# First-layer start-up: rope tables built earlier, PSUM banks and scratch reassigned around the split adaLN modulation sums

A Trainium2 kernel in raw Bass, reviewed for correctness before it was run.

## The reference

~~~python
import jax, jax.numpy as jnp
from jax import lax
import numpy as np
D_MODEL = 1024
BATCH = 1
SEQ = 512
DEPTH = 2
HEAD_DIM = 64
A_HEADS = 8
A_KV_HEADS = 2
B_HEADS = 8
B_KV_HEADS = 2
IDX_HEADS = 8
IDX_DIM = 64
WINDOW = 128
BLOCK = 128
TOPK_MAX = 256
ROPE_THETA = 10000.0
D_FF = ((-(-8 * D_MODEL // 3)) + 255) // 256 * 256
ALPHA = (2.0 * DEPTH) ** 0.25
BETA = (8.0 * DEPTH) ** -0.25
A_Q = A_HEADS * HEAD_DIM
A_KV = A_KV_HEADS * HEAD_DIM
B_Q = B_HEADS * HEAD_DIM
B_KV = B_KV_HEADS * HEAD_DIM
I_Q = IDX_HEADS * IDX_DIM
I_K = IDX_DIM
I_W = IDX_HEADS
_PIECES = [A_Q, A_KV, A_KV, B_Q, B_KV, B_KV, I_Q, I_K]
SPLITS = [int(v) for v in np.cumsum(_PIECES)]
D_IN = SPLITS[-1] + I_W
kernel_name = "hybrid_swa_sink_dsa_deepnorm_adaln"
def layer_norm(x, g, b, eps=1e-5):
    xf = x.astype(jnp.float32)
    mu = jnp.mean(xf, -1, keepdims=True)
    var = jnp.mean(jnp.square(xf - mu), -1, keepdims=True)
    return ((xf - mu) * lax.rsqrt(var + eps) * g.astype(jnp.float32) + b.astype(jnp.float32)).astype(x.dtype)
def rms_norm(x, g, eps=1e-6):
    xf = x.astype(jnp.float32)
    ms = jnp.mean(jnp.square(xf), -1, keepdims=True)
    return (xf * lax.rsqrt(ms + eps) * g.astype(jnp.float32)).astype(x.dtype)
def rope(x, pos):
    half = x.shape[-1] // 2
    inv = ROPE_THETA ** (-jnp.arange(half, dtype=jnp.float32) / half)
    ang = pos.astype(jnp.float32)[..., None] * inv
    cos = jnp.cos(ang)[:, :, None, :]
    sin = jnp.sin(ang)[:, :, None, :]
    xf = x.astype(jnp.float32)
    x1, x2 = xf[..., :half], xf[..., half:]
    return jnp.concatenate([x1 * cos - x2 * sin, x2 * cos + x1 * sin], -1).astype(x.dtype)
def swa_with_sinks(q, k, v, sinks):
    B, S, H, D = q.shape
    KVH = k.shape[2]
    G = H // KVH
    nb = S // BLOCK
    qb = q.reshape(B, nb, BLOCK, KVH, G, D)
    kb = k.reshape(B, nb, BLOCK, KVH, D)
    vb = v.reshape(B, nb, BLOCK, KVH, D)
    pad = jnp.zeros_like(kb[:, :1])
    kk = jnp.concatenate([jnp.concatenate([pad, kb[:, :-1]], 1), kb], axis=2)
    vv = jnp.concatenate([jnp.concatenate([pad, vb[:, :-1]], 1), vb], axis=2)
    s = jnp.einsum('bnqhgd,bnkhd->bnhgqk', qb, kk).astype(jnp.float32) * (D ** -0.5)
    qi = jnp.arange(BLOCK)[:, None]
    kj = jnp.arange(2 * BLOCK)[None, :]
    delta = BLOCK + qi - kj
    band = (delta >= 0) & (delta < WINDOW)
    has_prev = (jnp.arange(nb) > 0)[:, None, None] | (kj >= BLOCK)[None]
    mask = band[None] & has_prev
    s = jnp.where(mask[None, :, None, None], s, -jnp.inf)
    sink = jnp.broadcast_to(sinks.astype(jnp.float32).reshape(1, 1, KVH, G, 1, 1), s.shape[:-1] + (1,))
    p = jax.nn.softmax(jnp.concatenate([s, sink], -1), axis=-1)[..., :-1].astype(v.dtype)
    o = jnp.einsum('bnhgqk,bnkhd->bnqhgd', p, vv)
    return o.reshape(B, S, H * D)
def dsa_sparse_attention(q, k, v, qi, ki, wi):
    B, S, H, D = q.shape
    KVH = k.shape[2]
    G = H // KVH
    nb = S // BLOCK
    topk = min(TOPK_MAX, S // 4)
    w_scaled = wi.astype(jnp.float32) * (IDX_HEADS ** -0.5 * IDX_DIM ** -0.5)
    bidx = jnp.arange(B)[:, None, None]
    key_pos = jnp.arange(S)
    def to_blocks(a):
        return a.reshape((B, nb, BLOCK) + a.shape[2:]).swapaxes(0, 1)
    def one_block(args):
        qb, qib, wb, n = args
        t = n * BLOCK + jnp.arange(BLOCK)
        rel = jax.nn.relu(jnp.einsum('bqhd,bsd->bqhs', qib, ki).astype(jnp.float32))
        score = jnp.einsum('bqhs,bqh->bqs', rel, wb)
        causal = key_pos[None, :] <= t[:, None]
        score = jnp.where(causal[None], score, -jnp.inf)
        _, sel = lax.top_k(score, topk)
        ks = k[bidx, sel]
        vs = v[bidx, sel]
        qg = qb.reshape(B, BLOCK, KVH, G, D)
        s = jnp.einsum('bqhgd,bqnhd->bqhgn', qg, ks).astype(jnp.float32) * (D ** -0.5)
        valid = (sel <= t[None, :, None])[:, :, None, None, :]
        s = jnp.where(valid, s, -jnp.inf)
        p = jax.nn.softmax(s, axis=-1).astype(v.dtype)
        o = jnp.einsum('bqhgn,bqnhd->bqhgd', p, vs)
        return o.reshape(B, BLOCK, H * D)
    out = lax.map(one_block, (to_blocks(q), to_blocks(qi), to_blocks(w_scaled), jnp.arange(nb)))
    return out.swapaxes(0, 1).reshape(B, S, H * D)
def hybrid_mixer(h, pos, w_in, sinks, g_a, g_b, w_o):
    B, S, _ = h.shape
    proj = h @ w_in
    qa, ka, va, qb, kb, vb, qi, ki, wi = jnp.split(proj, SPLITS, axis=-1)
    def heads(a, n):
        return a.reshape(B, S, n, -1)
    qa = rope(heads(qa, A_HEADS), pos)
    ka = rope(heads(ka, A_KV_HEADS), pos)
    va = heads(va, A_KV_HEADS)
    qb = rope(heads(qb, B_HEADS), pos)
    kb = rope(heads(kb, B_KV_HEADS), pos)
    vb = heads(vb, B_KV_HEADS)
    qi = rope(heads(qi, IDX_HEADS), pos)
    ki = rope(ki[:, :, None, :], pos)[:, :, 0, :]
    ya = swa_with_sinks(qa, ka, va, sinks)
    yb = dsa_sparse_attention(qb, kb, vb, qi, ki, wi)
    y = jnp.concatenate([rms_norm(ya, g_a), rms_norm(yb, g_b)], -1)
    return y @ w_o
def swiglu(h, w_gate, w_up, w_down):
    return (jax.nn.silu(h @ w_gate) * (h @ w_up)) @ w_down
def setup_inputs(seed: int = 0) -> dict:
    key = jax.random.key(seed)
    ks = jax.random.split(key, 20)
    f32 = jnp.float32
    nrm = lambda k, shape, s: jax.random.normal(k, shape, f32) * s
    x = nrm(ks[0], (BATCH, SEQ, D_MODEL), 1.0)
    c = nrm(ks[1], (BATCH, D_MODEL), 1.0)
    offset = jax.random.randint(ks[2], (BATCH, 1), 0, 1024, dtype=jnp.int32)
    positions = offset + jnp.arange(SEQ, dtype=jnp.int32)[None, :]
    w_ada = nrm(ks[3], (DEPTH, D_MODEL, 6 * D_MODEL), 0.5 * D_MODEL ** -0.5)
    b_ada = nrm(ks[4], (DEPTH, 6 * D_MODEL), 0.01)
    col_scale = np.ones((D_IN,), np.float32)
    col_scale[SPLITS[1]:SPLITS[2]] = BETA
    col_scale[SPLITS[4]:SPLITS[5]] = BETA
    w_in = nrm(ks[5], (DEPTH, D_MODEL, D_IN), D_MODEL ** -0.5) * jnp.asarray(col_scale)
    attn_sinks = nrm(ks[6], (DEPTH, A_HEADS), 1.0)
    g_a = 1.0 + nrm(ks[7], (DEPTH, A_Q), 0.02)
    g_b = 1.0 + nrm(ks[8], (DEPTH, B_Q), 0.02)
    w_o = nrm(ks[9], (DEPTH, A_Q + B_Q, D_MODEL), BETA * (A_Q + B_Q) ** -0.5)
    ln1_g = 1.0 + nrm(ks[10], (DEPTH, D_MODEL), 0.02)
    ln1_b = nrm(ks[11], (DEPTH, D_MODEL), 0.02)
    w_gate = nrm(ks[12], (DEPTH, D_MODEL, D_FF), D_MODEL ** -0.5)
    w_up = nrm(ks[13], (DEPTH, D_MODEL, D_FF), D_MODEL ** -0.5)
    w_down = nrm(ks[14], (DEPTH, D_FF, D_MODEL), BETA * D_FF ** -0.5)
    ln2_g = 1.0 + nrm(ks[15], (DEPTH, D_MODEL), 0.02)
    ln2_b = nrm(ks[16], (DEPTH, D_MODEL), 0.02)
    return {"x": x, "c": c, "positions": positions, "w_ada": w_ada, "b_ada": b_ada,
            "w_in": w_in, "attn_sinks": attn_sinks, "g_a": g_a, "g_b": g_b, "w_o": w_o,
            "ln1_g": ln1_g, "ln1_b": ln1_b, "w_gate": w_gate, "w_up": w_up, "w_down": w_down,
            "ln2_g": ln2_g, "ln2_b": ln2_b}
def reference(x, c, positions, w_ada, b_ada, w_in, attn_sinks, g_a, g_b, w_o,
              ln1_g, ln1_b, w_gate, w_up, w_down, ln2_g, ln2_b):
    c_act = jax.nn.silu(c)
    for l in range(DEPTH):
        mod = (c_act @ w_ada[l] + b_ada[l])[:, None, :]
        sh1, sc1, gt1, sh2, sc2, gt2 = jnp.split(mod, 6, axis=-1)
        h = x * (1.0 + sc1) + sh1
        y = hybrid_mixer(h, positions, w_in[l], attn_sinks[l], g_a[l], g_b[l], w_o[l])
        x = layer_norm(ALPHA * x + (1.0 + gt1) * y, ln1_g[l], ln1_b[l])
        h = x * (1.0 + sc2) + sh2
        y = swiglu(h, w_gate[l], w_up[l], w_down[l])
        x = layer_norm(ALPHA * x + (1.0 + gt2) * y, ln2_g[l], ln2_b[l])
    return x
_drawn_inputs = setup_inputs
def setup_inputs(seed=0):
    import zlib
    import numpy as np
    out = dict(_drawn_inputs(seed))
    spreads = {}
    factors = {'attn_sinks': 4.013, 'g_a': 6.032, 'g_b': 5.72}
    for name, (base, spread) in spreads.items():
        noise = np.random.default_rng([zlib.crc32(name.encode()), seed]).standard_normal(out[name].shape)
        drawn = base * np.exp(spread * noise) if base else spread * noise
        out[name] = __import__('jax').numpy.asarray(drawn.astype(out[name].dtype))
    for name, factor in factors.items():
        out[name] = (out[name] * factor).astype(out[name].dtype)
    return out
~~~

## The kernel before

This version passed the check below.

Parts that the change does not touch are left out, as marked.

~~~python
from contextlib import ExitStack
import numpy as np
import concourse.bass as bass
from concourse import mybir
F32 = mybir.dt.float32
F32R = mybir.dt.float32r
I32 = mybir.dt.int32
ALU = mybir.AluOpType
ACT = mybir.ActivationFunctionType
P = 128
D_MODEL, SEQ, DEPTH = 1024, 512, 2
HD = 64
HEADS = 8
KV_HEADS = 2
PAIRS = HEADS // KV_HEADS
TOPK = min(256, SEQ // 4)
D_FF = ((-(-8 * D_MODEL // 3)) + 255) // 256 * 256
ALPHA = (2.0 * DEPTH) ** 0.25
LN_EPS, RMS_EPS = 1e-5, 1e-6
ROPE_THETA = 10000.0
T = SEQ // P
KD = D_MODEL // P
HALF = D_MODEL // 2
FC = D_FF // P
FG = (12, FC - 12)
PW = 1024
CW = (512, 328, 512, 256, 512)
CK = (2, 2, 2, 4, 2)
CP = tuple(KD // k for k in CK)
C0P = tuple(sum(CP[:c]) for c in range(5))
WO_P = sum(CP)
GU_P = (WO_P + 8, WO_P + 8 + 2 * FG[0] + FG[0])
DN_P = (GU_P[0] + 2 * FG[0], GU_P[1] + 2 * FG[1])
NP = DN_P[1] + FG[1]
RING = 4
assert NP % RING == 0 and NP == 92 and D_MODEL == 1024 and SEQ == 512
PHASES = [(C0P[c], CP[c]) for c in range(5)] + [(WO_P, 4), (WO_P + 4, 4)]
# ... lines 38 to 40 left out
BANKS = {0: 0, 1: 4, 2: 0, 3: 0, WO0: 0, WO1: 4, DN00: 0, DN01: 4, DN10: 4, DN11: 0}
GU_BANK = (4, 0)
UNITS = [("A", t) for t in range(T)] + [("B", 0), ("B", 1), ("B", 3), ("B", 2)]
IDX_TILES = (3, 2, 1)
WO0_ORDER = (0, 3, 1, 2)
SC_AT = (None, 0, 256, 640)
SC_W = 1152
P_RING = 4
QB_BANK = 5
QB_FREE = 40
PAIRS_FROM = 48
PT_RING = 4
DVE_HEADS = (3, 7)
LAG_T, LAG_V = 3, 5
LAG_NORM, LAG_ROOT, LAG_SCALE, LAG_Y, LAG_SPLIT = 6, 7, 8, 11, 12
QB_FRONT = 3
QB_STEPS = (None,) * QB_FRONT + (1,) + tuple(4 + 5 * n // 2 for n in range((T - 1) * CP[4]))
ROPE_AT = tuple(QB_STEPS[CP[4] * t + CP[4] - 1] + 2 for t in range(T))
QB_AT = (9, 21, 30, 45)
ASIDE_AT = (12, 18, 24, 30)
ASIDE_FROM = 3 * KD + 4
WO_AT = (42, 47, 52, 57)
GATE_AT = 63
GAIN_AT = (39, 44, 49, 54, 58, 60, 62, 64)
AFFINE_AT = (4, 8, 18, 28)
EARLY_ROUNDS = 2
INDEX_ROUNDS = 3
ROUNDS_AT = {1: [5 * n // 2 for n in range(TOPK // 8 - EARLY_ROUNDS)],
             2: [8, 12, 16, 19, 24, 26, 29] + [39, 41, 43, 46, 48, 50, 52],
             3: [1 + 13 * n // 4 for n in range(TOPK // 8 - EARLY_ROUNDS - INDEX_ROUNDS)]}
ROUND_TILES = {i: [t for t in IDX_TILES if i in ROUNDS_AT[t]] for i in range(64)}
MASKS_AT = {36: (1,), 41: (3,), 54: (2,)}
SH1, SC1, SH2, SC2, GT1, GT2 = range(6)
ADA_ORDER = ((0, SH1), (0, SC1), (0, SH2), (0, GT1), (0, SC2), (1, SH1), (1, SC1), (1, SH2), (1, SC2),
             (0, GT2), (1, GT1), (1, GT2))
ADA_COLUMNS = 8
SUM_FIRST = ((1, 3, 6), (8, 9, 11))
VECTOR_FIRST = ((0, 2, 4, 5, 7), (10, 12, 13, 14, 15))
MOD_WIDE = (P, 64)
KE = 4
KH = KE // 2
EARLY = KE * P
LATE = slice(EARLY, D_MODEL)
TAKEN = -3.3e38
CUT = -3.1e38
NEG = -1.0e38
# ... lines 87 to 90 left out
def build_trunk(nc, x, c_col, positions, inv_freq, weights, w_ada, b_ada, b_gate, ln_col, ln_row, sinks, g_col, out):
    with ExitStack() as ctx:
        def sb(name, shape, dt=F32, on=ctx):
            return on.enter_context(nc.sbuf_tensor(name, shape, dt))
        def sem(name):
            return ctx.enter_context(nc.semaphore(name))
        bank = [ctx.enter_context(nc.psum_tensor(f"bank{i}", [P, 512], F32)) for i in range(8)]
# ... lines 98 to 224 left out
        ada_used = sem("ada_used")
        ada_half = sem("ada_half")
        ada_scaled = sem("ada_scaled")
        ada_summed = sem("ada_summed")
        mod_taken = sem("mod_taken")
        late_taken = sem("late_taken")
        early_reduced = sem("early_reduced")
        early_taken = sem("early_taken")
        late_sum = sem("late_sum")
        late_coef = sem("late_coef")
        late_transposed = sem("late_transposed")
        late_scaled_dve = sem("late_scaled_dve")
        late_scaled_act = sem("late_scaled_act")
        late_hi = sem("late_hi")
        late_lo = sem("late_lo")
        mod_reduced = sem("mod_reduced")
        gate_in = [sem("gate_in0"), sem("gate_in1")]
        gt_spread = sem("gt_spread")
        gt_taken = sem("gt_taken")
        dve_step = sem("dve_step")
        rope_angle = sem("rope_angle")
        rope_table = sem("rope_table")
        def mod_column(g, k, n):
            b, at = (2 + k // 4, (k % 4) * P) if g == 0 else (6, k * 64)
            return bank[b][:, at:at + n]
        def late_column(g, k, n):
            at = (KE * g + k - KE) * 64
            return bank[4][:, at:at + n]
        def late_bank(k):
            return bank[KE + (k + 1 - KE) % 4]
        def columns_to(g):
            return sum(v not in (GT1, GT2) for _, v in ADA_ORDER[:g + 1])
        def acc_of(g):
            return g % 2 if g < 5 else int(g not in (9, 11))
        def converted(l, p):
            return l * NP + p + 1
        def used(l, p):
            return RING + l * NP + p + 1
        def gained(p):
            l, j = p // NP, (p % NP - WO_P) % 4
# ... lines 265 to 323 left out
        def rope_views(c, t):
# ... lines 325 to 327 left out
            return heads, [a.rearrange("p (h d) -> p h d", h=heads)
                           for a in (v, parts[:, 0:heads * HD], parts[:, 512:512 + heads * HD])]
        def rotate(engine, c, t, src=None):
            heads, (v, a, b) = rope_views(c, t)
            if src is not None:
# ... lines 333 to 343 left out
        def _(sp):
# ... lines 345 to 357 left out
            for n in range(2 * KD):
                sp.dma_start(first_ada[n][:, LATE], w_ada[n // KD, n % KD][:, LATE]).then_inc(ada_late_in[n], 16)
            load_w(2)
            load_w(3)
# ... lines 362 to 372 left out
        def _(pool):
# ... lines 374 to 387 left out
            def rope(l, c, t):
# ... lines 389 to 391 left out
                if at_roped(l, c, t) > 1:
                    pool.wait_ge(roped, at_roped(l, c, t) - 1)
                rotate(nc.gpsimd, c, t).then_inc(rotated, 1)
                pool.wait_ge(rotated, at_roped(l, c, t))
                rotate_sum(nc.gpsimd, c, t).then_inc(roped, 1)
            def rope_keys(l, t):
                pool.wait_ge(proj_evac, at_evac(l, 3, t))
                pool.wait_ge(keys_roped, at_roped(l, 3, t) - 1)
                rotate(nc.gpsimd, 3, t).then_inc(keys_rotated, 1)
                pool.wait_ge(keys_rotated, T * l + t + 1)
                rotate_sum(nc.gpsimd, 3, t).then_inc(keys_roped, 1)
            def gain(l, j):
                p = l * NP + WO_P + j
# ... lines 405 to 414 left out
            def affine(stage, t):
                pool.wait_ge(row_in, 32 * stage)
                pool.wait_ge(x_transposed, at_tile(stage, t))
                for half in range(2):
                    cols = slice(half * HALF, (half + 1) * HALF)
                    m = nc.gpsimd.tensor_tensor(xs[:, t, cols], xs[:, t, cols], g_row[:, cols], ALU.mult)
                m.then_inc(affine_scaled, 1)
                pool.wait_ge(affine_scaled, t + 1)
                for half in range(2):
                    cols = slice(half * HALF, (half + 1) * HALF)
                    m = nc.gpsimd.tensor_tensor(xs[:, t, cols], xs[:, t, cols], b_row[:, cols], ALU.add)
                m.then_inc(affine_done, 1)
            def ln_rows(stage):
# ... lines 428 to 430 left out
                pool.dma_start(b_row[:], ln_row[stage - 1, 1:2, :].to_broadcast([P, D_MODEL])).then_inc(row_in, 16)
            nc.gpsimd.memset(minus_half[:], -0.5).then_inc(pool_step, 1)
            nc.gpsimd.memset(ident[:], 0.0).then_inc(pool_step, 1)
            nc.gpsimd.memset(band[:], 0.0).then_inc(pool_step, 1)
            nc.gpsimd.memset(ones[:], 1.0).then_inc(consts, 1)
            pool.wait_ge(pool_step, 3)
            nc.gpsimd.affine_select(out=ident[:], in_=ident[:], compare_op=ALU.not_equal, fill=1.0, base=0,
                                    pattern=[[-1, P]], channel_multiplier=1).then_inc(consts, 1)
            nc.gpsimd.affine_select(out=band[:, 0:P], in_=band[:, 0:P], compare_op=ALU.is_ge, fill=NEG, base=-1,
                                    pattern=[[1, P]], channel_multiplier=-1).then_inc(consts, 1)
            nc.gpsimd.affine_select(out=band[:, P:2 * P], in_=band[:, P:2 * P], compare_op=ALU.is_ge, fill=NEG,
                                    base=0, pattern=[[-1, P]], channel_multiplier=1).then_inc(consts, 1)
            summed = 0
            for part, cols in enumerate((slice(0, EARLY), LATE)):
                for g in range(2):
                    first, total = SUM_FIRST[g][:2]
                    for i, n in enumerate(SUM_FIRST[g][1:]):
                        pool.wait_ge(ada_scaled, 6 * part + 3 * g + i + 2)
                        if i > 0:
                            pool.wait_ge(ada_summed, summed)
                        nc.gpsimd.tensor_tensor(first_ada[total][:, cols], first_ada[total][:, cols],
                                                first_ada[n if i else first][:, cols], ALU.add)\
                            .then_inc(ada_summed, 1)
                        summed += 1
            for l in range(DEPTH):
                if l == 0:
                    ada_fetch(2 * KD + 4 + RING)
                    pool.wait_ge(tables_ready, 1)
                if l == 0:
                    ada_fetch(3 * KD + 4)
                else:
                    for t in range(T):
                        rope(l, 0, t)
                pool.wait_ge(roped, at_roped(l, 0, T - 1))
                for g in range(KV_HEADS):
                    other = slice((1 - g) * HD, (2 - g) * HD)
                    nc.gpsimd.memset(kT[other, :, g, :], 0.0).then_inc(keys_zeroed, 1)
                    pool.wait_ge(keys_zeroed, 2 * l + g + 1)
                if l == 0:
# ... lines 470 to 510 left out
        def _(pe):
# ... lines 512 to 538 left out
            def first_mod(g, vector, first):
                if not vector:
                    pe.wait_ge(ada_summed, 2 * (g + 1))
                part = ada_acc[:, g, :] if vector else first_ada[SUM_FIRST[g][1]]
                for k in range(KE):
                    if vector and k == 0:
                        pe.wait_ge(ada_half, 5 * (g + 1))
                    m = pe.matmul(mod_column(g, k, MOD_WIDE[g]), part[:, k * P:(k + 1) * P],
                                  ones[:, 0:MOD_WIDE[g]], start=first and k % (512 // MOD_WIDE[g]) == 0,
# ... lines 548 to 550 left out
            def late_mod():
                for vector in (False, True):
                    for g in range(2):
                        if vector:
                            pe.wait_ge(late_sum, 5 * (g + 1))
                        else:
                            pe.wait_ge(ada_summed, 4 + 2 * (g + 1))
                        part = ada_acc[:, g, :] if vector else first_ada[SUM_FIRST[g][1]]
                        for k in range(KE, KD):
# ... lines 560 to 564 left out
            def early_transpose(t):
# ... lines 566 to 575 left out
                m.then_inc(x_transposed, 1)
            def late_transpose(k):
                for t in range(T):
                    m = pe.transpose(late_bank(k)[:, t * P:(t + 1) * P], xs[:, t, k * P:(k + 1) * P], ident[:])
                m.then_inc(late_transposed, 1)
            def keep_clock(count):
                for n in range(count):
                    pe.matmul(bank[7][:, 0:2 * P], ident[:], band[:], start=True, stop=True)
# ... lines 584 to 590 left out
            def fresh_piece(dst, l, p, a_hi, a_lo, rows, k0, nk, width, first, last):
# ... lines 592 to 602 left out
                return m
            def accumulate(l, q, j0, j1, a_hi, a_lo, nk, width, wait_tile, wait_rows=None):
                p0, n = PHASES[q]
                for j in range(j0, j1):
# ... lines 607 to 673 left out
            def open_first():
                p0, n = PHASES[0]
                def product(t, k, a, w, first=False, last=False):
                    at = (k % CK[0]) * CW[0]
                    return pe.matmul(bank[BANKS[0] + t][:], a[:, k, t * P:(t + 1) * P],
                                     w[:, slot(0, p0 + k // CK[0]), at:at + CW[0]], start=first, stop=last)
                def pairs(t, j, a, w):
                    for k in range(CK[0] * j, CK[0] * (j + 1)):
                        m = product(t, k, a, w, k == 0 and a is hT_hi and w is w_hi)
                    return m
                early = range(KE // CK[0])
                pe.wait_ge(h_hi, at_tile(0, 0))
                pe.wait_ge(hi_ready, converted(0, p0))
# ... lines 687 to 700 left out
                    for j in early:
                        pairs(t, j, hT_hi, w_hi)
                    if t == 1:
                        early_transpose(T - 1)
                    pe.wait_ge(h_lo, at_tile(0, t))
                    for j in early:
                        pairs(t, j, hT_lo, w_hi)
                        m = pairs(t, j, hT_hi, w_lo)
                        if t == T - 1:
                            m.then_inc(piece_used, 1)
                pe.wait_ge(h_scaled_dve, scaled_dve(0, T - 1))
                pe.wait_ge(h_scaled_act, at_tile(0, T - 1))
                for k in range(KE, KD - 1):
                    late_transpose(k)
                late_mod()
                pe.wait_ge(late_taken, 2)
                late_transpose(KD - 1)
                j = KE // CK[0]
                pe.wait_ge(late_hi, 1)
                pe.wait_ge(hi_ready, converted(0, p0 + j))
                for t in range(T):
                    pairs(t, j, hT_hi, w_hi)
                pe.wait_ge(late_lo, 1)
                for t in range(T):
                    pairs(t, j, hT_lo, w_hi)
                pe.wait_ge(lo_ready, converted(0, p0 + j))
                for t in range(T):
                    m = pairs(t, j, hT_hi, w_lo)
                m.then_inc(piece_used, 1)
# ... lines 730 to 787 left out
            def wait_bank2(l, before):
# ... lines 789 to 794 left out
                else:
                    pe.wait_ge(proj_evac, at_evac(l, 3, T - 1))
                    if l == 0:
                        pe.wait_ge(mod_taken, 3)
            def transpose_q(l, c, t, before=None):
                pe.wait_ge(roped, at_roped(l, c, t))
                if c == 0:
# ... lines 802 to 1045 left out
                    accumulate(l, q, 2 if q == DN00 else 0, PHASES[q][1], gu_hi, gu_lo, 2, 512, wait_tile, wait_rows)
                    return
                accumulate(l, q, 0, PHASES[q][1] - 4, gu_hi, gu_lo, 2, 512, wait_tile)
                for t in range(T):
                    finish_tile(l, q, t, gu_hi, gu_lo, wait_tile)
                    if l + 1 < DEPTH and t > 0:
                        transpose_x(2 * l + 2, t - 1, 4)
            pe.wait_ge(consts, 4)
            pe.wait_ge(ada_scaled, 2)
            keep_clock(4)
            first_mod(0, True, True)
            first_mod(0, False, False)
            keep_clock(6)
            first_mod(1, False, True)
            keep_clock(2)
            first_mod(1, True, False)
            early_transpose(0)
            keep_clock(3)
            for l in range(DEPTH):
                if l == 0:
                    open_first()
                else:
                    project_first(l)
                project(l, 1, 0, 4)
                project(l, 2, 0, 1)
                for t in range(T):
                    transpose_q(l, 0, t)
# ... lines 1073 to 1120 left out
        def _(act):
# ... lines 1122 to 1192 left out
            def relu(l, i, h):
                act.wait_ge(idx_scored, 24 * l + 8 * i + h + 1)
                part = index_bank(h)[:, 0:(IDX_TILES[i] + 1) * P]
                nc.scalar.activation(part, part, ACT.Relu).then_inc(relu_done, 1)
            def exponential(l, u, h):
                lo, hi = keys_of(UNITS[u])
# ... lines 1199 to 1267 left out
            def build_early(t, upto):
# ... lines 1269 to 1279 left out
                nc.scalar.activation(hT_hi[:, 0:KE, t * P:(t + 1) * P],
                                     h_part(0, t)[:, 0:EARLY].rearrange("p (k s) -> p k s", k=KE), ACT.Copy)\
                    .then_inc(h_hi, 1)
            def scale_late(g):
                for n in SUM_FIRST[g]:
                    act.wait_ge(ada_late_in[n], 16)
                    nc.scalar.activation(first_ada[n][:, LATE], first_ada[n][:, LATE], ACT.Copy,
                                         scale=cc[:, 1, n % KD:n % KD + 1]).then_inc(ada_scaled, 1)
            def build_late(i):
                k = KE + 2 * i
                part = h_part(0, i)
                act.wait_ge(late_coef, 1)
                act.wait_ge(late_transposed, 2 * i + 1)
                act.wait_ge(h_lo, at_tile(0, 2 + i))
                act.wait_ge(h_hi, at_tile(0, 2 + i))
                nc.scalar.activation(part[:, 0:512], late_bank(k)[:], ACT.Identity, scale=hcoef[:, 0, 0, k:k + 1],
                                     bias=hcoef[:, 0, 1, k:k + 1]).then_inc(late_scaled_act, 1)
                act.wait_ge(late_scaled_act, i + 1)
                act.wait_ge(late_scaled_dve, i + 1)
                nc.scalar.activation(hT_hi[:, k:k + 2, :], part[:].rearrange("p (k s) -> p k s", k=2), ACT.Copy)\
                    .then_inc(late_hi, 1)
            act.dma_start(cc[:, 0, :], c_col).then_inc(c_in, 16)
            act.dma_start(angles[:, 0, 0:32], inv_freq.to_broadcast([P, 32])).then_inc(pos_in, 16)
            act.dma_start(angles[:, 0, 32:36].bitcast(I32), positions).then_inc(pos_in, 16)
            for dst, src in ((modb[:], b_ada), (lnc[:], ln_col), (gcol[:], g_col)):
                act.dma_start(dst, src).then_inc(small_in, 16)
            act.dma_start(nsink[:], sinks.to_broadcast([P, DEPTH, HEADS])).then_inc(small_in, 16)
            act.wait_ge(c_in, 16)
            nc.scalar.activation(cc[:, 1, :], cc[:, 0, :], ACT.Silu).then_inc(rope_table, 1)
            nc.scalar.sem_inc(gate_read, 2)
            act.wait_ge(rope_table, 1)
            for n in SUM_FIRST[0] + SUM_FIRST[1]:
                act.wait_ge(ada_first_in[n], 16)
                nc.scalar.activation(first_ada[n][:, 0:EARLY], first_ada[n][:, 0:EARLY], ACT.Copy,
                                     scale=cc[:, 1, n % KD:n % KD + 1]).then_inc(ada_scaled, 1)
            convert(0, 1)
            build_early(0, 1)
            convert(0, 2)
            for t in range(1, T):
                build_early(t, 2)
            scale_late(0)
            scale_late(1)
            convert(0, 3)
            build_late(0)
            build_late(1)
            convert(0, C0P[1] + 2)
            act.wait_ge(rope_angle, 1)
            nc.scalar.activation(angles[:, 1, 0:256], scores[:, 2 * P:4 * P], ACT.Sin).then_inc(rope_table, 1)
            for l in range(DEPTH):
                for c in range(2):
                    if c == 1:
                        convert(l, C0P[2] + 2)
                    for t in range(T):
                        if (l, c) != (0, 0):
                            evacuate(l, c, t)
                        if c == 0 and t == 1:
                            convert(l, C0P[1] + 2)
                    convert(l, C0P[c + 1] + 3 + c)
                for t in range(T):
                    copy_q(l, 0, t)
# ... lines 1340 to 1382 left out
        def _(dve):
            steps = [0]
            top_step = {t: 0 for t in IDX_TILES}
            conv = [0]
            def step(ins):
                steps[0] += 1
                ins.then_inc(dve_step, 1)
# ... lines 1390 to 1400 left out
            def ada_group(g, k0=0, k1=KD):
                for k in range(k0, k1):
                    n = g * KD + k
                    if k > 0:
                        dve.wait_ge(ada_used, n)
                    ada_piece(n, k, g)
            def first_vector(g):
                for i, n in enumerate(VECTOR_FIRST[g]):
                    dve.wait_ge(ada_first_in[n], 16)
                    part = bank[0][:]
                    out = ada_acc[:, g, 0:EARLY] if n == VECTOR_FIRST[g][-1] else part
                    c = cc[:, 1, n % KD:n % KD + 1]
                    dve.wait_ge(ada_half, 5 * g + i)
                    if i == 0:
                        m = nc.vector.tensor_scalar(out, first_ada[n][:, 0:EARLY], c, None, ALU.mult)
                    else:
                        m = nc.vector.scalar_tensor_tensor(out=out, in0=first_ada[n][:, 0:EARLY], scalar=c,
                                                           in1=part, op0=ALU.mult, op1=ALU.add)
                    m.then_inc(ada_half, 1)
            def late_vector(g):
                acc = ada_acc[:, g, LATE]
                for i, n in enumerate(VECTOR_FIRST[g]):
                    c = cc[:, 1, n % KD:n % KD + 1]
                    dve.wait_ge(ada_late_in[n], 16)
                    if i == 0:
                        m = nc.vector.tensor_scalar(acc, first_ada[n][:, LATE], c, None, ALU.mult)
                    else:
                        dve.wait_ge(late_sum, 5 * g + i)
                        m = nc.vector.scalar_tensor_tensor(out=acc, in0=first_ada[n][:, LATE], scalar=c, in1=acc,
                                                           op0=ALU.mult, op1=ALU.add)
                    m.then_inc(late_sum, 1)
            def take_early():
                dve.wait_ge(early_reduced, 1)
                nc.vector.tensor_tensor(mod[:, 0, 0:KE], bank[2][:, 0:KE * P:P], modb[:, 0, 0:KE], ALU.add)\
                    .then_inc(early_taken, 1)
                dve.wait_ge(early_reduced, 2)
                nc.vector.tensor_tensor(mod[:, 1, 0:KE], bank[6][:, 0:64 * KE:64], modb[:, 1, 0:KE], ALU.add)\
                    .then_inc(early_taken, 1)
                dve.wait_ge(early_taken, 2)
            def take_late():
                dve.wait_ge(mod_reduced, 2)
                for g in range(2):
                    nc.vector.tensor_tensor(mod[:, g, KE:KD], bank[4][:, 256 * g:256 * (g + 1):64], modb[:, g, KE:KD],
                                            ALU.add).then_inc(late_taken, 1)
                dve.wait_ge(late_taken, 2)
                nc.vector.sem_inc(mod_taken, 2)
            def first_coefficients(k0, k1, ready):
                ks = slice(k0, k1)
                nc.vector.scalar_tensor_tensor(out=hcoef[:, 0, 0, ks], in0=mod[:, 1, ks], scalar=1.0,
                                               in1=lnc[:, 0, 0, ks], op0=ALU.add, op1=ALU.mult)
                step(nc.vector.scalar_tensor_tensor(out=hcoef[:, 0, 1, ks], in0=mod[:, 1, ks], scalar=1.0,
                                                    in1=lnc[:, 0, 1, ks], op0=ALU.add, op1=ALU.mult))
                nc.vector.tensor_tensor(hcoef[:, 0, 1, ks], hcoef[:, 0, 1, ks], mod[:, 0, ks], ALU.add)\
# ... lines 1454 to 1463 left out
            def split_early(t):
                dve.wait_ge(h_hi, at_tile(0, t))
                cols = slice(t * P, (t + 1) * P)
                nc.vector.tensor_tensor(hT_lo[:, 0:KE, cols],
                                        h_part(0, t)[:, 0:EARLY].rearrange("p (k s) -> p k s", k=KE),
                                        hT_hi[:, 0:KE, cols].bitcast(F32), ALU.subtract).then_inc(h_lo, 1)
            def scale_late(i):
                k = KE + 2 * i + 1
# ... lines 1472 to 1483 left out
            def ada_piece(n, k, g):
# ... lines 1485 to 1493 left out
                else:
                    nc.vector.scalar_tensor_tensor(out=acc, in0=ada_w[:, n % RING, :], scalar=cc[:, 1, k:k + 1],
                                                   in1=acc, op0=ALU.mult, op1=ALU.add).then_inc(ada_used, 1)
            def take_mod(g, b):
                dve.wait_ge(mod_reduced, columns_to(g))
# ... lines 1499 to 1557 left out
            def add_index_head(l, i, h):
# ... lines 1559 to 1565 left out
                if h == 0:
                    nc.vector.tensor_scalar(sc, part, weight, None, ALU.mult).then_inc(idx_acc, 1)
                else:
                    nc.vector.scalar_tensor_tensor(out=sc, in0=part, scalar=weight, in1=sc, op0=ALU.mult, op1=ALU.add)\
# ... lines 1570 to 1575 left out
            def top_max(t):
                sc = scores[:, SC_AT[t]:SC_AT[t] + (t + 1) * P]
                dve.wait_ge(dve_step, top_step[t])
                nc.vector.max(top8[:, t, :], sc).then_inc(dve_step, 1)
                steps[0] += 1
                top_step[t] = steps[0]
# ... lines 1582 to 1723 left out
            def affine(stage, t):
                dve.wait_ge(row_in, 32 * stage)
                dve.wait_ge(x_transposed, at_tile(stage, t))
                step(nc.vector.tensor_tensor(xs[:, t, :], xs[:, t, :], g_row[:], ALU.mult))
                nc.vector.tensor_tensor(xs[:, t, :], xs[:, t, :], b_row[:], ALU.add).then_inc(affine_done, 1)
                dve.wait_ge(affine_done, at_tile(stage - 1, t))
            def rope_tables():
                two_pi = 2.0 * np.pi
                c1 = np.float32(np.round(two_pi * 2 ** 8) / 2 ** 8)
                c2 = np.float32(np.round((two_pi - float(c1)) * 2 ** 20) / 2 ** 20)
                c3 = np.float32(two_pi - float(c1) - float(c2))
                magic = 1.5 * 2 ** 23
                pos_f = top8[:, 0, 0:T]
                step(nc.vector.tensor_copy(pos_f, angles[:, 0, 32:36].bitcast(I32)))
                ang = angles[:, 0, 64:192]
                for t in range(T):
                    m = nc.vector.tensor_scalar(ang[:, t * 32:(t + 1) * 32], angles[:, 0, 0:32],
                                                pos_f[:, t:t + 1], None, ALU.mult)
                step(m)
                turns = scores[:, 0:2 * P]
                nc.vector.tensor_scalar(turns[:, 0:128], ang, 1.0 / two_pi, None, ALU.mult)
                step(nc.vector.tensor_scalar(turns[:, 128:256], ang, 1.0 / two_pi, 0.25, ALU.mult, ALU.add))
                step(nc.vector.tensor_scalar(turns, turns, magic, None, ALU.add))
                step(nc.vector.tensor_scalar(turns, turns, -magic, None, ALU.add))
                r = angles[:, 1, 0:256]
                for i in range(2):
                    m = nc.vector.scalar_tensor_tensor(out=r[:, i * 128:(i + 1) * 128],
                                                       in0=turns[:, i * 128:(i + 1) * 128], scalar=-float(c1),
                                                       in1=ang, op0=ALU.mult, op1=ALU.add)
                step(m)
                step(nc.vector.scalar_tensor_tensor(out=r, in0=turns, scalar=-float(c2), in1=r,
                                                    op0=ALU.mult, op1=ALU.add))
                reduced = scores[:, 2 * P:4 * P]
                step(nc.vector.scalar_tensor_tensor(out=reduced, in0=turns, scalar=-float(c3), in1=r,
                                                    op0=ALU.mult, op1=ALU.add))
                r = reduced
                step(nc.vector.tensor_scalar(r[:, 128:256], r[:, 128:256], float(np.float32(np.pi / 2)), None,
                                             ALU.add))
                pi = float(np.nextafter(np.float32(np.pi), np.float32(0)))
                nc.vector.tensor_scalar(r, r, pi, -pi, ALU.min, ALU.max).then_inc(rope_angle, 1)
            def rope_signs():
                dve.wait_ge(rope_table, 2)
                s = angles[:, 1, 0:128].rearrange("p (t d) -> p t d", t=T)
                c = angles[:, 1, 128:256].rearrange("p (t d) -> p t d", t=T)
                nc.vector.tensor_scalar(sin_t[:, :, 0:32], s, -1.0, None, ALU.mult)
                nc.vector.tensor_copy(sin_t[:, :, 32:64], s)
                nc.vector.tensor_copy(cos_t[:, :, 0:32], c)
                nc.vector.tensor_copy(cos_t[:, :, 32:64], c).then_inc(tables_ready, 1)
                dve.wait_ge(tables_ready, 1)
            def attention(l):
                for i in range(64 + LAG_SPLIT):
# ... lines 1775 to 1785 left out
                    if 0 <= i - LAG_T < 64:
                        u, h = (i - LAG_T) // 8, (i - LAG_T) % 8
                        if on_dve(u, h):
                            copy_p(l, u, h)
                    for lag, part in ((LAG_NORM, norm_y), (LAG_ROOT, ask_root), (LAG_SPLIT, split_y)):
                        if (i - lag) % 8 == 7 and i > lag:
                            part(l, (i - lag) // 8)
# ... lines 1793 to 1803 left out
            def feed(l, g):
# ... lines 1805 to 1808 left out
                def low_half(i, j):
                    s = (s0 + j) % RING
                    dve.wait_ge(hi_ready, i * 4 + converted(l, p0 + j))
                    nc.vector.tensor_tensor(w_lo[:, s, :], w_raw[:, s, :], w_hi[:, s, :].bitcast(F32),
                                            ALU.subtract).then_inc(lo_ready, 1)
                def ada_pieces(i, acc, k0, k1):
                    for k in range(k0, k1):
                        n = 4 * KD + k
# ... lines 1817 to 1819 left out
                        else:
                            dve.wait_ge(ada_used, i * KD + n)
                            m = nc.vector.scalar_tensor_tensor(out=acc, in0=ada_w[:, n % RING, :],
                                                               scalar=cc[:, 1, k:k + 1], in1=acc,
                                                               op0=ALU.mult, op1=ALU.add)
                        m.then_inc(ada_used, 1)
                for i0, i1 in ((0, 1), (1, 5), (5, 6)) if with_ada else ((0, FG[g] // 2),):
                    with dve.Fori(i0, i1) as i:
                        for f in range(2):
                            if with_ada and i0 > 0:
                                ada_pieces(i, ada_acc[:, acc_of(4 + i0), :], 4 * f, 4 * f + 4)
                            low_half(i, 2 * f + 4)
                            dve.wait_ge(piece_used, i * 4 + used(l, p0 + 2 * f + 1))
# ... lines 1833 to 1836 left out
                            dve.wait_ge(gu_hi_ready, i * 2 + (f0 + f + 1))
                            at = bass.ds(i * 2 + f, 1)
                            nc.vector.tensor_tensor(gu_lo[:, at, :], gu[:, f:f + 1, :],
                                                    gu_hi[:, at, :].bitcast(F32), ALU.subtract)\
                                .then_inc(gu_lo_ready, 1)
                            dve.wait_ge(gu_lo_ready, i * 2 + (f0 + f + 1))
                        if with_ada and i1 == 5:
                            dve.wait_ge(mod_reduced, i + 4)
                            nc.vector.tensor_tensor(mod[:, bass.ds(i + 4, 1), :],
                                                    bank[3][:, 0:KD].unsqueeze(1),
                                                    modb[:, bass.ds(i + 4, 1), :], ALU.add).then_inc(mod_taken, 1)
                if with_ada:
                    dve.wait_ge(mod_taken, ADA_COLUMNS)
                conv[0] += 4 * (FG[g] // 2)
            nc.vector.sem_inc(gu_ready, 2)
            dve.wait_ge(consts, 4)
            nc.vector.sem_inc(ada_used, 2 * KD)
            dve.wait_ge(rope_table, 1)
            first_vector(0)
            first_vector(1)
            dve.wait_ge(small_in, 16 * 4)
            take_early()
            first_coefficients(0, KE, coef_ready)
            scale_early(0)
            convert(0, 1)
            split_early(0)
            scale_early(1)
            convert(0, 2)
            split_early(1)
            scale_early(2)
            split_early(2)
            scale_early(T - 1)
            split_early(T - 1)
            late_vector(0)
            late_vector(1)
            take_late()
            first_coefficients(KE, KD, late_coef)
            scale_late(0)
            scale_late(1)
            split_late(0)
            convert(0, 3)
            split_late(1)
            convert(0, C0P[1] + 1)
            dve.wait_ge(pos_in, 16 * 2)
            rope_tables()
            step(nc.vector.tensor_scalar(nsink[:], nsink[:], -1.0, None, ALU.mult))
            rope_signs()
            for l in range(DEPTH):
                convert(l, 4)
                if l == 0:
                    for t in range(2):
                        rope_direct(t)
                    ada_group(2, 0, 2)
                    convert(l, C0P[1] + 2)
                    for t in range(2, T):
                        rope_direct(t)
                    convert(l, C0P[1] + 3)
# ... lines 1894 to 1997 left out
def kernel(x, c, positions, w_ada, b_ada, w_in, attn_sinks, g_a, g_b, w_o,
# ... lines 1999 to 2029 left out
    for name, a in arrays.items():
        a = np.ascontiguousarray(a)
        ins[f"in_{name}"] = a
        aps[name] = nc.dram_tensor(f"in_{name}", a.shape, mybir.dt.from_np(a.dtype), kind="ExternalInput").ap()
    out = nc.dram_tensor("trunk_out", (T, P, D_MODEL), F32, kind="ExternalOutput").ap()
# ... lines 2035 to 2038 left out
~~~

## The change

The change shortens the start of layer 0. GpSimd now casts the positions and forms the rope angles. VectorE reduces the angles between its two early modulation sums, using PSUM banks 1 and 3 as scratch, so ScalarE can run the Sine before the weight conversions begin. The late-half modulation sums on VectorE run in PSUM bank 4 instead of in place in SBUF. The late column sums on TensorE move to bank 7, the last two late transposes follow them, and the clock-keeping matmuls are redistributed.

~~~diff
--- before.py
+++ after.py
@@ -242,15 +242,17 @@
         gt_spread = sem("gt_spread")
         gt_taken = sem("gt_taken")
         dve_step = sem("dve_step")
         rope_angle = sem("rope_angle")
+        positions_cast = sem("positions_cast")
+        angle_made = sem("angle_made")
         rope_table = sem("rope_table")
         def mod_column(g, k, n):
             b, at = (2 + k // 4, (k % 4) * P) if g == 0 else (6, k * 64)
             return bank[b][:, at:at + n]
         def late_column(g, k, n):
             at = (KE * g + k - KE) * 64
-            return bank[4][:, at:at + n]
+            return bank[7][:, at:at + n]
         def late_bank(k):
             return bank[KE + (k + 1 - KE) % 4]
         def columns_to(g):
             return sum(v not in (GT1, GT2) for _, v in ADA_ORDER[:g + 1])
@@ -451,8 +453,20 @@
                         nc.gpsimd.tensor_tensor(first_ada[total][:, cols], first_ada[total][:, cols],
                                                 first_ada[n if i else first][:, cols], ALU.add)\
                             .then_inc(ada_summed, 1)
                         summed += 1
+                        if (part, g, i) == (0, 0, 0):
+                            pool.wait_ge(pos_in, 16 * 2)
+                            pool.wait_ge(ada_summed, summed)
+                            nc.gpsimd.tensor_copy(top8[:, 0, 0:T], angles[:, 0, 32:36].bitcast(I32))\
+                                .then_inc(positions_cast, 1)
+                            pool.wait_ge(positions_cast, 1)
+                            for t in range(T):
+                                if t > 0:
+                                    pool.wait_ge(angle_made, t)
+                                nc.gpsimd.tensor_scalar(angles[:, 0, 64 + t * 32:96 + t * 32], angles[:, 0, 0:32],
+                                                        top8[:, 0, t:t + 1], None, ALU.mult).then_inc(angle_made, 1)
+                            pool.wait_ge(angle_made, T)
             for l in range(DEPTH):
                 if l == 0:
                     ada_fetch(2 * KD + 4 + RING)
                     pool.wait_ge(tables_ready, 1)
@@ -709,13 +723,15 @@
                         if t == T - 1:
                             m.then_inc(piece_used, 1)
                 pe.wait_ge(h_scaled_dve, scaled_dve(0, T - 1))
                 pe.wait_ge(h_scaled_act, at_tile(0, T - 1))
-                for k in range(KE, KD - 1):
+                for k in range(KE, KE + 2):
                     late_transpose(k)
+                keep_clock(4)
                 late_mod()
                 pe.wait_ge(late_taken, 2)
-                late_transpose(KD - 1)
+                for k in range(KE + 2, KD):
+                    late_transpose(k)
                 j = KE // CK[0]
                 pe.wait_ge(late_hi, 1)
                 pe.wait_ge(hi_ready, converted(0, p0 + j))
                 for t in range(T):
@@ -1054,11 +1070,11 @@
             pe.wait_ge(ada_scaled, 2)
             keep_clock(4)
             first_mod(0, True, True)
             first_mod(0, False, False)
-            keep_clock(6)
+            keep_clock(1)
             first_mod(1, False, True)
-            keep_clock(2)
+            keep_clock(3)
             first_mod(1, True, False)
             early_transpose(0)
             keep_clock(3)
             for l in range(DEPTH):
@@ -1311,8 +1327,10 @@
             for n in SUM_FIRST[0] + SUM_FIRST[1]:
                 act.wait_ge(ada_first_in[n], 16)
                 nc.scalar.activation(first_ada[n][:, 0:EARLY], first_ada[n][:, 0:EARLY], ACT.Copy,
                                      scale=cc[:, 1, n % KD:n % KD + 1]).then_inc(ada_scaled, 1)
+            act.wait_ge(rope_angle, 1)
+            nc.scalar.activation(angles[:, 1, 0:256], bank[3][:, 0:2 * P], ACT.Sin).then_inc(rope_table, 1)
             convert(0, 1)
             build_early(0, 1)
             convert(0, 2)
             for t in range(1, T):
@@ -1322,10 +1340,8 @@
             convert(0, 3)
             build_late(0)
             build_late(1)
             convert(0, C0P[1] + 2)
-            act.wait_ge(rope_angle, 1)
-            nc.scalar.activation(angles[:, 1, 0:256], scores[:, 2 * P:4 * P], ACT.Sin).then_inc(rope_table, 1)
             for l in range(DEPTH):
                 for c in range(2):
                     if c == 1:
                         convert(l, C0P[2] + 2)
@@ -1409,25 +1425,28 @@
                     dve.wait_ge(ada_first_in[n], 16)
                     part = bank[0][:]
                     out = ada_acc[:, g, 0:EARLY] if n == VECTOR_FIRST[g][-1] else part
                     c = cc[:, 1, n % KD:n % KD + 1]
-                    dve.wait_ge(ada_half, 5 * g + i)
+                    if g + i > 0:
+                        dve.wait_ge(ada_half, 5 * g + i)
                     if i == 0:
                         m = nc.vector.tensor_scalar(out, first_ada[n][:, 0:EARLY], c, None, ALU.mult)
                     else:
                         m = nc.vector.scalar_tensor_tensor(out=out, in0=first_ada[n][:, 0:EARLY], scalar=c,
                                                            in1=part, op0=ALU.mult, op1=ALU.add)
                     m.then_inc(ada_half, 1)
             def late_vector(g):
-                acc = ada_acc[:, g, LATE]
+                part = bank[4][:]
                 for i, n in enumerate(VECTOR_FIRST[g]):
                     c = cc[:, 1, n % KD:n % KD + 1]
+                    out = ada_acc[:, g, LATE] if n == VECTOR_FIRST[g][-1] else part
                     dve.wait_ge(ada_late_in[n], 16)
+                    if g + i > 0:
+                        dve.wait_ge(late_sum, 5 * g + i)
                     if i == 0:
-                        m = nc.vector.tensor_scalar(acc, first_ada[n][:, LATE], c, None, ALU.mult)
+                        m = nc.vector.tensor_scalar(out, first_ada[n][:, LATE], c, None, ALU.mult)
                     else:
-                        dve.wait_ge(late_sum, 5 * g + i)
-                        m = nc.vector.scalar_tensor_tensor(out=acc, in0=first_ada[n][:, LATE], scalar=c, in1=acc,
+                        m = nc.vector.scalar_tensor_tensor(out=out, in0=first_ada[n][:, LATE], scalar=c, in1=part,
                                                            op0=ALU.mult, op1=ALU.add)
                     m.then_inc(late_sum, 1)
             def take_early():
                 dve.wait_ge(early_reduced, 1)
@@ -1732,16 +1751,10 @@
                 c1 = np.float32(np.round(two_pi * 2 ** 8) / 2 ** 8)
                 c2 = np.float32(np.round((two_pi - float(c1)) * 2 ** 20) / 2 ** 20)
                 c3 = np.float32(two_pi - float(c1) - float(c2))
                 magic = 1.5 * 2 ** 23
-                pos_f = top8[:, 0, 0:T]
-                step(nc.vector.tensor_copy(pos_f, angles[:, 0, 32:36].bitcast(I32)))
                 ang = angles[:, 0, 64:192]
-                for t in range(T):
-                    m = nc.vector.tensor_scalar(ang[:, t * 32:(t + 1) * 32], angles[:, 0, 0:32],
-                                                pos_f[:, t:t + 1], None, ALU.mult)
-                step(m)
-                turns = scores[:, 0:2 * P]
+                turns = bank[1][:, 0:2 * P]
                 nc.vector.tensor_scalar(turns[:, 0:128], ang, 1.0 / two_pi, None, ALU.mult)
                 step(nc.vector.tensor_scalar(turns[:, 128:256], ang, 1.0 / two_pi, 0.25, ALU.mult, ALU.add))
                 step(nc.vector.tensor_scalar(turns, turns, magic, None, ALU.add))
                 step(nc.vector.tensor_scalar(turns, turns, -magic, None, ALU.add))
@@ -1752,9 +1765,9 @@
                                                        in1=ang, op0=ALU.mult, op1=ALU.add)
                 step(m)
                 step(nc.vector.scalar_tensor_tensor(out=r, in0=turns, scalar=-float(c2), in1=r,
                                                     op0=ALU.mult, op1=ALU.add))
-                reduced = scores[:, 2 * P:4 * P]
+                reduced = bank[3][:, 0:2 * P]
                 step(nc.vector.scalar_tensor_tensor(out=reduced, in0=turns, scalar=-float(c3), in1=r,
                                                     op0=ALU.mult, op1=ALU.add))
                 r = reduced
                 step(nc.vector.tensor_scalar(r[:, 128:256], r[:, 128:256], float(np.float32(np.pi / 2)), None,
@@ -1852,8 +1865,10 @@
             dve.wait_ge(consts, 4)
             nc.vector.sem_inc(ada_used, 2 * KD)
             dve.wait_ge(rope_table, 1)
             first_vector(0)
+            dve.wait_ge(angle_made, T)
+            rope_tables()
             first_vector(1)
             dve.wait_ge(small_in, 16 * 4)
             take_early()
             first_coefficients(0, KE, coef_ready)
@@ -1876,10 +1891,8 @@
             split_late(0)
             convert(0, 3)
             split_late(1)
             convert(0, C0P[1] + 1)
-            dve.wait_ge(pos_in, 16 * 2)
-            rope_tables()
             step(nc.vector.tensor_scalar(nsink[:], nsink[:], -1.0, None, ALU.mult))
             rope_signs()
             for l in range(DEPTH):
                 convert(l, 4)
~~~

## The check

The check is the build for the chip, then a run in the instruction-level simulator with its race detector on. The run must end, and the outputs must be finite and agree with the reference within bounds. The ways it can end:

A. it passes
B. a data race: two accesses to the same memory (SBUF, PSUM or DRAM) that nothing orders, a PSUM bank conflict among them
C. a semaphore race: a wait that different increments can meet, or an increment or clear that is not ordered with a wait and can change what the wait sees
D. deadlock or hang: instructions wait on each other for ever, whether the build finds the cycle, the simulator stops, or the run times out
E. NaN or inf turns up in an output or on the way
F. wrong values: finite, but they differ from the reference by more than the check allows
G. a read of memory that was never written or still holds another tile's data, or an access out of bounds
H. the build refuses the kernel: no space, an operand or instruction that the hardware rules do not allow, or a check of the builder such as low-precision accumulation
I. the chip stops the program with an error

## The review, before the run

**Bank 4 and bank 7, late modulation (least trusted).** Before the change, `late_column` returned `bank[4]`. `late_mod` summed over partitions into it, and `take_late` read `bank[4][:, 256 * g:256 * (g + 1):64]`.

After the change, `late_column` returns `bank[7]`, and `late_vector` takes `part = bank[4][:]` as its running sum. `take_late` lies between the hunk ending at old line 1433 and the one starting at 1732. The offset is +19 on both sides, so nothing there changed. It still reads bank 4.

At that moment bank 4 holds the scratch of `late_vector(1)`. Group 1 overwrote group 0, and the fifth product goes to `ada_acc`. What remains is the sum of pieces 10, 12, 13 and 14, unreduced over partitions. The true column sums in bank 7 are read by nobody, and `late_transpose(6)` then overwrites them.

So `mod[:, 0, 4:8]` and `mod[:, 1, 4:8]` (SH1 and SC1 of layer 0, channels 512 to 1023) become bias plus unrelated partial products. With silu(c) at about 0.6 rms, the true values have a spread near 0.5 × 0.6 = 0.3. The values taken have a spread near 0.5/32 × 0.6 × 2 = 0.02. Half of the channels of h are therefore mis-scaled and mis-shifted by about 0.3. That reaches the projections, the top-k selection and the output, far beyond rounding.

**Whether this shows up as something else first.**
- All 512 columns of bank 4 were written by `late_vector`, so the read is not uninitialised.
- The last writer is VectorE itself, ordered by `late_sum` waits. The next PE writer, `late_transpose(7)`, follows `pe.wait_ge(late_taken, 2)`. No race arises.
- The values stay finite.

**Bank 4 scratch against the early readers.** `split_early(T - 1)` waits for `h_hi` of the last tile, which ScalarE signals after its early scaling. The early transposes and their readers are finished before `late_vector` writes.

**Bank 7.** `keep_clock(4)`, `late_mod` and `late_transpose(6)` are all PE in program order. They come after the `h_scaled_dve` and `h_scaled_act` waits, and `build_late(1)` waits for `late_transposed` 3. The transposes still run k = 4, 5, 6, 7, so the counts hold.

**Banks 1 and 3 as rope scratch.** VectorE finishes there before `take_early` and `coef_ready`. The Sine precedes `build_early` in ScalarE's order. PE opens banks 0 to 3 only after `h_hi`. The early `mod_column` uses bank 2 for g = 0 (k//4 = 0) and bank 6 for g = 1. The body of `early_transpose` is hidden; it would conflict only if it used bank 1 or 3, which is unlikely because those hold accumulators.

**PSUM operands.** The Trainium skill's PSUM page allows a VectorE instruction one tensor input from PSUM. Each rope operation with two tensor inputs pairs `turns` with `ang` or `r`, both in SBUF there. `late_vector` pairs `first_ada` with the bank. All writes are fp32.

**Semaphores.**
- `positions_cast` gets 1 increment. `angle_made` gets 4, and VectorE waits for T = 4.
- `pos_in` reaches 32 from two DMAs.
- `rope_table` reaches 1 at Silu and 2 at Sine. The Sine cannot run until `rope_angle`, which follows VectorE's wait for 1.
- `late_sum` and `ada_half` get five increments per group against waits of 5g + i. Only the waits for 0 are dropped.
- `dve_step` loses two steps, and its count is kept by `step`.

**Deadlock.** GpSimd's angle work needs `ada_scaled` 2 and the position DMAs. ScalarE makes all six early scalings before it waits on `rope_angle`. VectorE needs only `angle_made` for the tables. No cycle appears.

**Indices.** Angles occupy columns 64 to 191 and positions 32 to 35. `late_column` ends at 448 + 64 = 512.

**Numerics of rope.** The arithmetic is the same on different engines, and positions below 1536 are exact in fp32.

Chances: A 2%, B 3%, C 1%, D 1%, E 1%, F 90%, G 1%, H 1%, I 0%.

Forecast: F

## The result

The version gave wrong values.

~~~text
output 0 (1, 512, 1024): relative error 5.937e-01 (under 2e-2 is asked for); farthest at (0, 355, 365): 2.393810987472534 for -0.3842763602733612
~~~

## Why

The fault is a moved producer whose consumer stayed behind. The change makes `late_column` return `bank[7][:, at:at + n]`, so `late_mod` forms the partition sums of the late half there. `take_late` is not in the diff and still reads `bank[4][:, 256 * g:256 * (g + 1):64]`. The same change gives bank 4 a new use, `part = bank[4][:]` in `late_vector`.

The order of events in layer 0 is this.
1. `late_vector(0)` and then `late_vector(1)` run their products in bank 4. In each group the fifth product goes to `ada_acc[:, g, LATE]`. Bank 4 is left with the running sum of pieces 10, 12, 13 and 14, the first four of `VECTOR_FIRST[1]`.
2. `late_mod` sums over partitions into bank 7. Its first half may run beside step 1; its second half waits for `late_sum`.
3. `take_late` waits for `mod_reduced` 2. That count says the sums in bank 7 are done, but the next line reads bank 4.
4. `late_taken` reaches 2, and `late_transpose` overwrites both banks: k = 6 goes to bank 7 and k = 7 to bank 4, by `late_bank`. The true sums were never read.

So `mod[:, g, KE:KD]` for g = 0 and 1, which is SH1 and SC1 of layer 0 for channels 512 to 1023, receives the bias plus unrelated numbers. Each should be a sum of 1024 products with a spread near 0.3. It gets four products from one partition, with a spread near 0.02, and both groups take theirs from pieces of SC1.

`first_coefficients(KE, KD, late_coef)` then builds a wrong scale and shift for half the channels of `h`, for all 512 tokens. The error enters every projection and the scores that pick the keys. The tool's farthest element is in channel 365, in the early half. That fits an error that passes through matrix products rather than one confined to the late channels.

Nothing else objects, for these reasons.
- All 512 columns of bank 4 were written, so no read of unwritten memory arises.
- The last writer and the reader are both VectorE, with semaphore waits between them.
- The next PE write to bank 4 stands behind `pe.wait_ge(late_taken, 2)`.
- The numbers are finite.

No repair is shown. The smallest one is in `take_late`: read `bank[7][:, 256 * g:256 * (g + 1):64]` (not run). The columns match, because `late_column` starts at `(KE * g + k - KE) * 64`, which is 0 to 192 for g = 0 and 256 to 448 for g = 1. The order also holds: `mod_reduced` stands before the read, and `late_taken` stands between the read and `late_transpose(KE + 2)`, the next write to bank 7. By the code as printed, this would remove the cause.

Putting `late_column` back on bank 4 alone would not do. In the printed lines the first half of `late_mod` itself waits only for `ada_summed`, so it could write bank 4 while `late_vector` still runs its sum there.

The rope move to GpSimd and to banks 1 and 3, the earlier Sine and the `keep_clock` counts have no visible part in the fault. The single run does not prove that they are free of error, and it does not split the 0.594 between causes.

## On a chip

The fault would do the same harm on a chip: VectorE would read stale but valid data from bank 4 and the kernel would end normally with wrong numbers. This rests on the code and was not run on a chip: the printed accesses to bank 4 around this read are ordered, and it is the bank number that is wrong.

## The review in hindsight

The review named the cause and the right letter. The deciding step was to ask, for a function whose returned bank had changed, who reads that bank, and then to show that the reader was outside every hunk: "The offset is +19 on both sides, so nothing there changed."

It then worked out what bank 4 holds at that moment, compared spreads of 0.02 and 0.3, and closed the other letters one by one: bank 4 fully written, ordered by `late_sum` and `late_taken`, finite. That separated wrong values from a race or an uninitialised read.

## What to carry to other kernels

When a change moves a result to another buffer or bank, list every reader of the old place and check that each one now reads the new place; a reader with its own hard-coded bank number does not follow a helper such as `late_column`. A semaphore wait can show that the producer has finished; it does not show that the consumer looks where the producer wrote. If the old place gets a new use in the same change, a stale reader can find initialised and ordered data, as here; then neither a race detector nor a check for unwritten memory objects, and it is left to the comparison with the reference to show it.
